# A change to a kernel

A Trainium2 kernel in Tile. Each change is traced through the code before it is run; then its result is given, and at the end why.

## The inputs

From the reference program:

~~~python
D_MODEL = 1024
BATCH = 1
SEQ = 1024
DEPTH = 1
EPS = 1e-6
A_WIDTH = 768
A_GROUPS = 4
A_GROUP_DIM = A_WIDTH // A_GROUPS
CHUNK = 128
B_PATTERNS = ((128, 1), (512, 4), (2048, 16))
B_GROUPS = len(B_PATTERNS)
B_HEADS_PER_GROUP = 4
B_HEADS = B_GROUPS * B_HEADS_PER_GROUP
B_HEAD_DIM = 64
B_QKV_WIDTH = B_HEADS * B_HEAD_DIM
B_OUT_WIDTH = B_HEADS_PER_GROUP * B_HEAD_DIM
BLOCK = 128
MEM_LEN = 256
M_HEADS = 4
M_HEAD_DIM = 128
M_WIDTH = M_HEADS * M_HEAD_DIM
N_BRANCHES = 3
REL_BUCKETS = 32
REL_MAX_DISTANCE = 2048
IN_SIZES = (A_WIDTH, A_WIDTH, A_WIDTH,
            B_QKV_WIDTH, B_QKV_WIDTH, B_QKV_WIDTH, B_OUT_WIDTH,
            M_WIDTH, M_WIDTH,
            N_BRANCHES * D_MODEL)
IN_TOTAL = sum(IN_SIZES)
kernel_name = "hybrid_sgu_dilated_memory_block"
_first_inputs = setup_inputs
_narrow_inputs = setup_inputs
~~~

The reference program's inputs, by name, type and shape:

~~~text
x: float32 [1, 1024, 1024]
mem: float32 [1, 256, 1024]
norm_w: float32 [1024]
w_in: float32 [1024, 8960]
gate_b: float32 [3, 1024]
a_v_norm_w: float32 [768]
a_v_norm_b: float32 [768]
a_spatial_w: float32 [4, 128, 128]
a_spatial_b: float32 [4, 128]
b_q_norm_w: float32 [64]
b_k_norm_w: float32 [64]
rel_bias: float32 [32, 12]
mem_norm_w: float32 [1024]
m_w_kv: float32 [1024, 1024]
m_q_norm_w: float32 [128]
m_k_norm_w: float32 [128]
proj_a: float32 [768, 1024]
proj_b: float32 [256, 1024]
proj_m: float32 [512, 1024]
w_out: float32 [1024, 1024]
~~~

## The kernel

This version passes the check below. Parts that the changes do not touch are left out, as marked.

~~~python
import math
from collections import deque
from contextlib import ExitStack
import numpy as np
import concourse.bass as bass
import concourse.tile as tile
from concourse import mybir
from concourse.masks import make_identity
from concourse._compat import with_exitstack
F32 = mybir.dt.float32
F32R = mybir.dt.float32r
I32 = mybir.dt.int32
AF = mybir.ActivationFunctionType
ALU = mybir.AluOpType
AX = mybir.AxisListType
PSUM = bass.MemoryType.PSUM
DRAM = bass.MemoryType.DRAM
P = 128
D = 1024
S = 1024
KT = D // P
EPS = 1e-6
NEG = -1e30
DIL = (1, 4, 16)
MEM = 256
AW = 768
PW = 384
WW = 512
PAIRS = 21
# ... lines 30 to 52 left out
):
    nc = tc.nc
    V, A, G, T = nc.vector, nc.scalar, nc.gpsimd, nc.tensor
    const = ctx.enter_context(tc.tile_pool(name="const", bufs=1))
    small = ctx.enter_context(tc.tile_pool(name="small", bufs=3))
    wpool = ctx.enter_context(tc.tile_pool(name="wpool", bufs=1))
    ps = ctx.enter_context(tc.tile_pool(name="ps", bufs=2, space=PSUM))
    dram = ctx.enter_context(tc.tile_pool(name="dram", bufs=1, space=DRAM))
    hstack = ExitStack()
    hpool = hstack.enter_context(tc.tile_pool(name="hpool", bufs=1))
    ident = const.tile([P, P], F32, name="ident")
    make_identity(nc, ident)
    ones = const.tile([P, P], F32, name="ones")
    V.memset(ones, 1.0)
    eps_c = const.tile([P, 1], F32, name="eps_c")
    V.memset(eps_c, EPS)
    warm = const.tile([P, 1], F32, name="warm")
    A.activation(out=warm, in_=eps_c, func=AF.Sqrt)
    colt = const.tile([P, 32], F32, name="colt")
# ... lines 72 to 74 left out
    wq8 = const.tile([P, 1], F32, name="wq8")
    gb = const.tile([P, 24], F32, name="gb")
    def load_consts():
        nc.sync.dma_start(out=colt, in_=cols)
        V.tensor_single_scalar(out=wq8, in_=colt[:, 16:17], scalar=0.125, op=ALU.mult)
        nc.sync.dma_start(out=gb, in_=gate_b)
        V.tensor_single_scalar(out=gb, in_=gb, scalar=0.5, op=ALU.mult)
    hh = hpool.tile([P, KT, S], F32R, name="hh")
    hl = hpool.tile([P, KT, S], F32R, name="hl")
    pages = []
    def page(shape, name, dtype=F32, tag="pg", **kw):
        return pages[-1].tile(shape, dtype, name=name, tag=tag, **kw)
    def rsqrt(a, n, scale):
        V.tensor_scalar(out=a, in0=a, scalar1=scale, scalar2=EPS, op0=ALU.mult, op1=ALU.add)
        y = small.tile([P, 32], F32, name="rs_y", tag="rs_y")[:, :n]
        t = small.tile([P, 32], F32, name="rs_t", tag="rs_t")[:, :n]
        V.tensor_single_scalar(out=y.bitcast(I32), in_=a.bitcast(I32), scalar=1, op=ALU.logical_shift_right)
        V.tensor_scalar(out=y.bitcast(I32), in0=y.bitcast(I32), scalar1=-1.0,
                        scalar2=float(0x5F3759DF), op0=ALU.mult, op1=ALU.add)
        for it in range(3):
            V.tensor_tensor(out=t, in0=y, in1=y, op=ALU.mult)
            V.tensor_tensor(out=t, in0=t, in1=a, op=ALU.mult)
            V.tensor_scalar(out=t, in0=t, scalar1=-0.5, scalar2=1.5, op0=ALU.mult, op1=ALU.add)
            V.tensor_tensor(out=a if it == 2 else y, in0=y, in1=t, op=ALU.mult)
    def split(hi, lo, y):
        A.copy(out=hi, in_=y)
        V.tensor_tensor(out=lo, in0=y, in1=hi.bitcast(F32), op=ALU.subtract)
    def raw(src, n, name):
        st = wpool.tile([P, WW], F32, name=f"ws_{name}", tag="ws", bufs=4)[:, :n]
        nc.sync.dma_start(out=st, in_=src)
        return st
    def parts(st, n, name):
        hi = wpool.tile([P, WW], F32R, name=f"wh_{name}", tag="wh", bufs=9)[:, :n]
        lo = wpool.tile([P, WW], F32R, name=f"wl_{name}", tag="wl", bufs=9)[:, :n]
        split(hi, lo, st)
        return hi, lo
    def piece(src, n, name):
        return parts(raw(src, n, name), n, name)
    def block(src, n, name):
        return [piece(src[:, k * n:(k + 1) * n], n, f"{name}_{k}") for k in range(KT)]
    def mm3(o, ah, al, bh, bl, first, last):
        T.matmul(o, lhsT=ah, rhs=bh, start=first, stop=False)
        T.matmul(o, lhsT=ah, rhs=bl, start=False, stop=False)
        T.matmul(o, lhsT=al, rhs=bh, start=False, stop=last)
    def load_cols(src, cw, name):
        n = cw // P
        kp = KT // n
        xs = []
        for i in range(n):
            xp = page([P, kp, cw], f"xs_{name}{i}")
            nc.sync.dma_start(out=xp, in_=src[:, i * kp * cw:(i + 1) * kp * cw].rearrange("p (k t) -> p k t", t=cw))
            xs.append(xp)
        return xs
    def squares(xs, cw, name, eng, levels=1):
        n = cw // P
        kp = KT // n
# ... lines 131 to 137 left out
        eng.tensor_tensor(out=s, in0=s, in1=sqs[1], op=ALU.add)
# ... lines 139 to 142 left out
    def sum_squares(sm, cw, name):
        s, m = sm
        pt = ps.tile([P, 512], F32, name=f"np_{name}", tag="tr")[:, :cw]
        for k in range(m):
            T.matmul(pt, lhsT=ones, rhs=s[:, k, :], start=k == 0, stop=k == m - 1)
        return pt
# ... lines 149 to 151 left out
        A.activation(out=rs, in_=pt, func=AF.Sqrt, scale=1.0 / D, bias=eps_c)
        V.reciprocal(out=rs, in_=rs)
# ... lines 154 to 163 left out
    def tok(ap3, k, g, j):
        d = DIL[g]
        if d == 1:
            return ap3[:, k, j * P:(j + 1) * P]
        if d == 4:
            r, b = divmod(j, 2)
            return ap3[:, k, 512 * b:512 * (b + 1)].rearrange("p (i r) -> p r i", r=4)[:, r, :]
        return ap3[:, k, :].rearrange("p (i r) -> p r i", r=8)[:, j, :]
    class Unit:
        pass
    scr_q = dram.tile([S, 512], F32, name="scr_q")
    mss = [const.tile([P, 16], F32, name=f"mss{hp}") for hp in range(2)]
    cstack = ExitStack()
    cpool = cstack.enter_context(tc.tile_pool(name="cpool", bufs=1, side="right"))
    th_ = [cpool.tile([P, 4, 512], F32R, name=f"th{w}") for w in range(4)]
    tl_ = [cpool.tile([P, 4, 512], F32R, name=f"tl{w}") for w in range(4)]
    with tc.tile_pool(name="spool", bufs=6, side="right") as spool:
# ... lines 181 to 183 left out
        def load_x(i):
            o = sum(widths[:i]) * KT
            xcs.append(load_cols(xT[:, o:o + widths[i] * KT], widths[i], f"x{i}"))
        sq_ = {}
        def square_x(i):
            sq_[i] = squares(xcs[i], widths[i], f"x{i}", G if i else V, 1 if i else 2)
        sm_ = {}
        def sum_x(i):
            sm_[i] = sum_squares(sq_[i], widths[i], f"x{i}")
        def norm_x(i):
            def dst(k0):
                if i < 2:
                    return tuple(h[:, k0:k0 + 4, 512 * i:512 * i + P] for h in (hh, hl))
                return tuple(h[:, k0:k0 + 4, :].rearrange("p k (b t) -> p k b t", b=2)[:, :, :, (i - 1) * P:i * P]
                             for h in (hh, hl))
            normalize(xcs[i], sm_[i], nw, dst, widths[i], f"x{i}", tag="rs", bufs=2)
# ... lines 200 to 212 left out
        def proj_mq(j, between=None):
            pt = ps.tile([P, 512], F32, name=f"pq_{j}", tag="pj", bufs=4)
            for k in range(KT):
                if k == 5 and between is not None:
                    sum_x(between)
                mm3(pt, tok(hh, k, 0, j), tok(hl, k, 0, j), wq_[k][0], wq_[k][1], k == 0, k == KT - 1)
            n = page([P, 512], f"qnat{j}", tag="qn", bufs=2)
            jk = page([P, P], f"qjk{j}", tag="jk", bufs=2)
            A.copy(out=n, in_=pt)
            for hd in range(4):
                A.activation(out=jk, in_=pt[:, hd * P:(hd + 1) * P], func=AF.Square,
                             accum_out=mss[hd // 2][:, 2 * j + hd % 2:2 * j + hd % 2 + 1])
            A.dma_start(out=scr_q[j * P:(j + 1) * P, :], in_=n)
# ... lines 226 to 259 left out
        proj_mq(7)
        pages.pop()
    scr_us = [dram.tile([P, S], F32, name=f"scr_us{i}") for i in range(6)]
    scr_zm = [dram.tile([P, S], F32, name=f"scr_zm{i}") for i in range(4)]
    scr_zb = [dram.tile([P, S], F32, name=f"scr_zb{i}") for i in range(2)]
    scr_g = [[dram.tile([P, S], F32, name=f"scr_g{br}{dt}") for dt in range(KT)] for br in range(3)]
    pairs = ([("u", i) for i in range(6)] + [("m", i) for i in range(2)] + [("b", 0)]
             + [("g", br, dt) for br in (1, 2, 0) for dt in range(0, KT, 2)])
    h11 = (hh[:, 0:4, 0:512], hl[:, 0:4, 0:512])
    h21 = (hh[:, 4:8, 0:512], hl[:, 4:8, 0:512])
    h22 = (hh[:, 4:8, 512:S], hl[:, 4:8, 512:S])
    rights = [h11, h21, (th_[1], tl_[1]), (th_[2], tl_[2]), (th_[0], tl_[0]), (th_[3], tl_[3]), h22]
    with tc.tile_pool(name="tpool", bufs=1, side="right") as tp:
        prepared = deque()
        steps = deque()
        def prep(i):
            w = {}
            def load(q):
                src = w_t[i][:, q * 512:(q + 1) * 512]
                if i % 2 == 0:
                    return raw(src, 512, f"t{i}{q}")
                st = tp.tile([P, 512], F32, name=f"wr_{i}{q}", tag="wr", bufs=4)
                nc.sync.dma_start(out=st, in_=src)
                return st
            def loads():
                w[11], w[12], w[21], w[22] = load(0), load(3), load(1), load(2)
            def out(st, q):
                prepared.append(parts(st, 512, f"t{i}_{q}"))
            def s1():
                w["s"] = tp.tile([P, 512], F32, name=f"s1_{i}", tag="s1")
                V.tensor_tensor(out=w["s"], in0=w[21], in1=w[22], op=ALU.add)
                V.tensor_tensor(out=w[21], in0=w[11], in1=w[21], op=ALU.subtract)
                V.tensor_tensor(out=w[11], in0=w["s"], in1=w[11], op=ALU.subtract)
                out(w[11], 1)
            def s6():
                V.tensor_tensor(out=w[12], in0=w[12], in1=w[11], op=ALU.subtract)
                out(w[12], 6)
            def first():
                out(w[11], 0)
            steps.extend([loads, first, lambda: out(w[12], 2), s1, lambda: out(w[21], 3), lambda: out(w["s"], 4),
                          lambda: out(w[22], 5), s6])
        def silu2(z, o, name):
            th = tp.tile([P, 512], F32, name=f"th_{name}", tag="th")
            A.activation(out=th, in_=z, func=AF.Tanh, scale=0.5)
            V.scalar_tensor_tensor(out=o, in0=th, scalar=1.0, in1=z, op0=ALU.add, op1=ALU.mult)
        def finish(kind, o, q, name):
            d = o[q // 2][:, 512 * (q % 2):512 * (q % 2) + 512]
            if kind[0] == "g":
                col = kind[1] * KT + kind[2] + q // 2
                A.activation(out=d, in_=d, func=AF.Tanh, scale=0.5, bias=gb[:, col:col + 1])
            elif kind[0] == "u" and q < 2:
                A.activation(out=d, in_=d, func=AF.Gelu)
            else:
                silu2(d, d, name)
            if kind[0] == "u" and q in (1, 2):
# ... lines 315 to 319 left out
        LOOK = 5
        for _ in range(LOOK + 1):
            steps.popleft()()
        for i, kind in enumerate(pairs):
            o = [tp.tile([P, S], F32, name=f"o{i}{c}", tag="o", bufs=3) for c in range(2)]
            sa, sab, sc_ = (tp.tile([P, 512], F32, name=f"s{c}{i}", tag=f"s{c}") for c in ("a", "ab", "c"))
            quarter = lambda q: o[q // 2][:, 512 * (q % 2):512 * (q % 2) + 512]
            def add(q, psum, s):
                V.tensor_tensor(out=quarter(q), in0=psum, in1=s, op=ALU.add)
                finish(kind, o, q, f"{i}{q}")
            for q in range(7):
# ... lines 331 to 335 left out
                acc = ps.tile([P, 512], F32, name=f"t{i}_{q}", tag="pj", bufs=4)
# ... lines 337 to 362 left out
    ypool = rstack.enter_context(tc.tile_pool(name="ypool", bufs=10, side="right"))
    pages.append(ypool)
    tab = const.tile([33, 12], F32, name="tab")
    scr_b = [dram.tile([4, P * PW], F32, name=f"scr_b{g}") for g in range(3)]
    ohs = []
    def bias_load():
        V.memset(tab[32:33, :], NEG)
        nc.sync.dma_start(out=tab[0:32, :], in_=rel)
        for g in range(3):
            ohs.append(page([33, PW], f"oh{g}"))
            nc.sync.dma_start(out=ohs[g], in_=onehot[:, g, :])
    def bias_rows(g):
        pb = ps.tile([P, 512], F32, name=f"pb{g}", tag="tr")
        T.matmul(pb[0:4, :PW], lhsT=tab[:, 4 * g:4 * g + 4], rhs=ohs[g], start=True, stop=True)
        br = page([4, PW], f"br{g}")
        V.tensor_copy(out=br, in_=pb[0:4, :PW])
        A.dma_start(out=scr_b[g].rearrange("h (q c) -> h q c", c=PW),
                    in_=br.unsqueeze(1).to_broadcast([4, P, PW]))
    att = ExitStack()
    ap_ = att.enter_context(tc.tile_pool(name="att", bufs=2, side="right"))
    oscr = [[dram.tile([S, 132], F32, name=f"oscr{g}{hp}") for hp in range(2)] for g in range(3)]
    queue = deque()
    pace = [0.0, 0.0]
    def spread(slots):
        pace[0], pace[1] = len(queue) / slots, 0.0
    def drain():
        while queue:
            queue.popleft()()
    def pump():
        pace[1] += pace[0]
        while pace[1] > 0.999 and queue:
            queue.popleft()()
            pace[1] -= 1.0
    def schedule(tiles, lags):
        stages = [f() for f in tiles]
        return [[stages[t - lags[q]][q] for q in range(len(lags) - 1, -1, -1) if 0 <= t - lags[q] < len(tiles)]
                for t in range(len(tiles) + lags[-1])]
    def stream(tiles, lags, start=(), wait=0):
        queue.extend(start)
        queue.extend([lambda: None] * wait)
        for step in schedule(tiles, lags):
            queue.extend(step)
    def proj_b(g, hp):
# ... lines 406 to 408 left out
        u.ss = small.tile([P, 32], F32, name=f"ss{g}{hp}", tag="ss")
        w = block(w_b[2 * g + hp], PW, f"b{g}{hp}")
        spread(64)
        for j in range(8):
            pt = ps.tile([P, 512], F32, name=f"pb_{g}{hp}{j}", tag="pj", bufs=4)
# ... lines 414 to 416 left out
            n = ap_.tile([P, 256], F32, name=f"nat_{g}{hp}{j}", tag="nat", bufs=11)
# ... lines 418 to 420 left out
            sq = ap_.tile([P, 256], F32, name=f"sq_{g}{hp}{j}", tag="sq")
# ... lines 422 to 431 left out
    def att_b_begin(u):
        g, hp = u.g, u.hp
        rsqrt(u.ss, 32, 1.0 / 64)
        u.bias = ap_.tile([P, 2, 256], F32, name=f"bias{g}{hp}", tag="bias")
        v = scr_b[g][2 * hp:2 * hp + 2, 127:127 + P * 383].rearrange("h (q c) -> q h c", c=383)
        c0 = 0 if g < 2 else 128
        G.dma_start(out=u.bias[:, :, c0:256], in_=v[:, :, c0:256])
    def att_b(u, j):
        g, hp = u.g, u.hp
        nm = f"{g}{hp}{j}"
        split = g < 2
        kc = (j % 4) * P
        prev = (g == 0 and j > 0) or (g == 1 and j % 2 == 1)
        nk = 2 if prev else 1
        W = nk * P
        c = Unit()
        def pn():
            n3 = u.nat[j].rearrange("p (a b) -> p a b", b=64)
            G.tensor_tensor(out=n3, in0=n3, in1=u.ss[:, 4 * j:4 * j + 4].unsqueeze(2).to_broadcast([P, 4, 64]),
                            op=ALU.mult)
        def s0():
            pt = ps.tile([P, 512], F32, name=f"qkt_{nm}", tag="tr")
            T.transpose(pt[:, 0:128], u.nat[j][:, 0:128], ident)
            T.transpose(pt[:, 128:256], u.nat[j][:, 128:256], ident)
            if j % 4 == 0:
                u.prev = getattr(u, "cur", None)
                u.cur = (ap_.tile([P, 512], F32R, name=f"kh_{nm}", tag="kh"),
                         ap_.tile([P, 512], F32R, name=f"kl_{nm}", tag="kl") if split else None)
            c.prev, (c.kh, c.kl) = u.prev, u.cur
            c.qh = qh = ap_.tile([P, 256], F32R, name=f"qh_{nm}", tag="qh", bufs=3)[:, :P]
            kh = c.kh[:, kc:kc + P]
            if split:
                c.ql = ap_.tile([P, 256], F32R, name=f"ql_{nm}", tag="ql", bufs=3)[:, :P]
# ... lines 465 to 473 left out
        def s1():
            c.pr = pr = ap_.tile([P, 2, 256], F32, name=f"pr_{nm}", tag="pr", bufs=4)
            c.ob = ob = ap_.tile([P, 132], F32, name=f"ob_{nm}", tag="ob", bufs=5)
            ng = small.tile([P, 2], F32, name=f"ng_{nm}", tag="ng")
            scs = []
            for e in range(2):
                r = slice(64 * e, 64 * e + 64)
                sc = ps.tile([P, 512], F32, name=f"sc_{nm}{e}", tag="sc")[:, :W]
                if not split:
                    T.matmul(sc, lhsT=c.qh[r].bitcast(F32), rhs=c.kh[r, kc:kc + P].bitcast(F32),
                             start=True, stop=True)
                elif prev and j % 4 == 0:
                    ph, pl = c.prev
                    mm3(sc[:, 0:128], c.qh[r], c.ql[r], ph[r, 384:512], pl[r, 384:512], True, True)
                    mm3(sc[:, 128:256], c.qh[r], c.ql[r], c.kh[r, 0:128], c.kl[r, 0:128], True, True)
                else:
                    ks = slice(kc - (nk - 1) * P, kc + P)
                    mm3(sc, c.qh[r], c.ql[r], c.kh[r, ks], c.kl[r, ks], True, True)
                scs.append(sc)
            for e in range(2):
                V.tensor_tensor_reduce(out=pr[:, e, :W], in0=scs[e], in1=u.bias[:, e, 256 - W:256], op0=ALU.add,
                                       op1=ALU.max, scale=1.0, scalar=-3e38, accum_out=ob[:, 128 + e:129 + e])
            V.tensor_single_scalar(out=ng, in_=ob[:, 128:130], scalar=-1.0, op=ALU.mult)
            for e in range(2):
                A.activation(out=pr[:, e, :W], in_=pr[:, e, :W], func=AF.Exp, bias=ng[:, e:e + 1],
                             accum_out=ob[:, 130 + e:131 + e])
        def s2():
            p2 = ps.tile([P, 512], F32, name=f"pt_{nm}", tag="tr")
            c.ph = ap_.tile([P, 512], F32R, name=f"pTh_{nm}", tag="pTh")
            c.pl = ap_.tile([P, 512], F32R, name=f"pTl_{nm}", tag="pTl")
            for b in range(nk):
                for e in range(2):
                    i = 2 * b + e
                    T.transpose(p2[:, i * P:(i + 1) * P], c.pr[:, e, b * P:(b + 1) * P], ident)
            A.copy(out=c.ph[:, :2 * W], in_=p2[:, :2 * W])
            V.tensor_tensor(out=c.pl[:, :2 * W], in0=p2[:, :2 * W], in1=c.ph[:, :2 * W].bitcast(F32),
                            op=ALU.subtract)
        def s3():
            po = ps.tile([P, 512], F32, name=f"po_{nm}", tag="tr")
# ... lines 513 to 526 left out
    def combine(yb, j):
        c = Unit()
        def load():
            c.cb = cb = page([P, 3, 2, 132], f"cb{j}")
            for hp in range(2):
                nc.sync.dma_start(out=cb[:, 0, hp, :], in_=oscr[0][hp][j * P:(j + 1) * P, :])
                v1 = oscr[1][hp].rearrange("(r i) c -> i r c", r=4)
                v2 = oscr[2][hp].rearrange("(r i) c -> i r c", r=8)
                nc.sync.dma_start(out=cb[:, 1, hp, :], in_=v1[32 * j:32 * j + 32])
                nc.sync.dma_start(out=cb[:, 2, hp, :], in_=v2[16 * j:16 * j + 16])
        def weights():
            cb = c.cb
            mx = small.tile([P, 4], F32, name=f"mx{j}", tag="mx")
            c.ew = ew = small.tile([P, 3, 2, 2], F32, name=f"ew{j}", tag="ew")
            dn = small.tile([P, 3, 2, 2], F32, name=f"dn{j}", tag="dn")
# ... lines 542 to 552 left out
        def sums():
            cb = c.cb
            for g in range(3):
                o4 = cb[:, g, :, 0:128].rearrange("p h (e d) -> p h e d", e=2)
                (V if g else G).tensor_tensor(out=o4, in0=o4, in1=c.ew[:, g].unsqueeze(3).to_broadcast([P, 2, 2, 64]),
                                              op=ALU.mult)
            ys = cb[:, 0, :, 0:128]
            V.tensor_tensor(out=ys, in0=ys, in1=cb[:, 1, :, 0:128], op=ALU.add)
            V.tensor_tensor(out=ys, in0=ys, in1=cb[:, 2, :, 0:128], op=ALU.add)
        def turn():
            pt = ps.tile([P, 512], F32, name=f"yt{j}", tag="tr")
            for hp in range(2):
                T.transpose(pt[:, hp * P:(hp + 1) * P], c.cb[:, 0, hp, 0:128], ident)
            for hp in range(2):
                A.copy(out=yb[hp][:, j * P:(j + 1) * P], in_=pt[:, hp * P:(hp + 1) * P])
        return load, weights, sums, turn
    MSC = 1.0 / math.sqrt(128.0)
    def kv_m(mh, ml):
        us = []
        ss = small.tile([P, 32], F32, name="kss", tag="ss")
        nat = []
        def project(w, b, name):
            pt = ps.tile([P, 512], F32, name=f"{name}{b}", tag="pj", bufs=4)
            for k in range(KT):
                c = slice(b * P, (b + 1) * P)
                mm3(pt, mh[k // 4][:, k % 4, c], ml[k // 4][:, k % 4, c], w[k][0], w[k][1], k == 0, k == KT - 1)
                pump()
            return pt
        w = block(w_kv[0], 512, "kvk")
        for b in range(2):
            pt = project(w, b, "pk")
            for hp in range(2):
                n = ap_.tile([P, 256], F32, name=f"knat_{hp}{b}", tag="nat", bufs=11)
                sq = ap_.tile([P, 256], F32, name=f"ksq_{hp}{b}", tag="sq")
# ... lines 587 to 599 left out
        for b in range(2):
            pt = project(w, b, "pv")
            v = ap_.tile([P, 512], F32, name=f"mv_{b}", tag="mv")
# ... lines 603 to 605 left out
        for hp in range(2):
# ... lines 607 to 610 left out
            u.kh = ap_.tile([P, 2, 256], F32R, name=f"mkh{hp}", tag="kh")
            u.kl = ap_.tile([P, 2, 256], F32R, name=f"mkl{hp}", tag="kl")
            for b in range(2):
                pt = ps.tile([P, 512], F32, name=f"kt_{hp}{b}", tag="tr")[:, :256]
# ... lines 615 to 623 left out
    def att_m(u, j):
# ... lines 625 to 627 left out
        def pl():
            c.nat = ap_.tile([P, 256], F32, name=f"mnat_{hp}{j}", tag="nat", bufs=11)
            nc.sync.dma_start(out=c.nat, in_=scr_q[j * P:(j + 1) * P, 256 * hp:256 * hp + 256])
        def pn():
            n3 = c.nat.rearrange("p (a b) -> p a b", b=128)
            G.tensor_tensor(out=n3, in0=n3, in1=u.ss[:, 2 * j:2 * j + 2].unsqueeze(2).to_broadcast([P, 2, 128]),
                            op=ALU.mult)
        def s0():
            pt = ps.tile([P, 512], F32, name=f"qt_{nm}", tag="tr")[:, :256]
            for e in range(2):
                T.transpose(pt[:, e * P:(e + 1) * P], c.nat[:, e * P:(e + 1) * P], ident)
            c.qh = ap_.tile([P, 256], F32R, name=f"qh_{nm}", tag="qh", bufs=3)
            c.ql = ap_.tile([P, 256], F32R, name=f"ql_{nm}", tag="ql", bufs=3)
            A.activation(out=c.qh, in_=pt, func=AF.Copy, scale=wmq)
            V.scalar_tensor_tensor(out=c.ql, in0=pt, scalar=wmq, in1=c.qh.bitcast(F32),
                                   op0=ALU.mult, op1=ALU.subtract)
        def s1():
            c.pr = pr = ap_.tile([P, 2, 256], F32, name=f"pr_{nm}", tag="pr", bufs=4)
            st = small.tile([P, 4], F32, name=f"st_{nm}", tag="st")
            for e in range(2):
                sc = ps.tile([P, 512], F32, name=f"sc_{nm}{e}", tag="sc")[:, :256]
                r = slice(e * P, (e + 1) * P)
                mm3(sc, c.qh[:, r], c.ql[:, r], u.kh[:, e, :], u.kl[:, e, :], True, True)
                V.tensor_reduce(out=st[:, e:e + 1], in_=sc, op=ALU.max, axis=AX.X)
                V.tensor_single_scalar(out=st[:, e:e + 1], in_=st[:, e:e + 1], scalar=-MSC, op=ALU.mult)
                A.activation(out=pr[:, e, :], in_=sc, func=AF.Exp, bias=st[:, e:e + 1], scale=MSC,
                             accum_out=st[:, 2 + e:3 + e])
            V.reciprocal(out=st[:, 2:4], in_=st[:, 2:4])
            G.tensor_tensor(out=pr, in0=pr, in1=st[:, 2:4].unsqueeze(2).to_broadcast([P, 2, 256]), op=ALU.mult)
        def s2():
            p2 = ps.tile([P, 512], F32, name=f"pt_{nm}", tag="tr")
            c.pT = ap_.tile([P, 512], F32, name=f"pT_{nm}", tag="pTh" if j % 2 else "pTl")
            for b in range(2):
                for e in range(2):
                    i = 2 * b + e
                    T.transpose(p2[:, i * P:(i + 1) * P], c.pr[:, e, b * P:(b + 1) * P], ident)
            (A.copy if j % 2 else V.tensor_copy)(out=c.pT, in_=p2)
        def s3():
            po = ps.tile([P, 512], F32, name=f"po_{nm}", tag="tr")[:, :256]
            for e in range(2):
                for b in range(2):
                    i = 2 * b + e
                    T.matmul(po[:, e * P:(e + 1) * P], lhsT=u.v[b][:, e * P:(e + 1) * P],
                             rhs=c.pT[:, i * P:(i + 1) * P], start=b == 0, stop=b == 1)
            for e in range(2):
                V.tensor_copy(out=u.y[e][:, j * P:(j + 1) * P], in_=po[:, e * P:(e + 1) * P])
# ... lines 674 to 691 left out
    scr_v = dram.tile([S, AW], F32, name="scr_v")
    def load_page(src, name):
        t = page([P, S], name)
        nc.sync.dma_start(out=t, in_=src)
        return t
    def z_mul(y, z):
        for i in range(2):
            t = slice(512 * i, 512 * i + 512)
            V.scalar_tensor_tensor(out=y[:, t], in0=z[:, t], scalar=0.5, in1=y[:, t], op0=ALU.mult, op1=ALU.mult)
# ... lines 701 to 703 left out
    def start_m(u):
        u.y = [page([P, S], f"ym{u.hp}{e}") for e in range(2)]
    def load_z(key, src):
        zs[key] = [load_page(t, f"z{key}{e}") for e, t in enumerate(src)]
    cs = schedule([(lambda j=j: combine(yb, j)) for j in range(8)], (0, 2, 3, 5))
# ... lines 709 to 717 left out
    queue.extend(lambda hp=hp: rsqrt(mss[hp], 16, 1.0 / 128) for hp in range(2))
# ... lines 719 to 722 left out
    LATE = 13
    spread(8 * LATE)
    ybs, yms = [], []
    def split_pages(y, name):
        h, l = page([P, S], f"{name}h", F32R), page([P, S], f"{name}l", F32R)
        split(h, l, y)
        return h, l
    VV = []
    def load_v(i):
        VV.append(page([P, KT, P], f"VV{i}"))
        nc.sync.dma_start(out=VV[i], in_=scr_v[:, i * P:(i + 1) * P].rearrange("(j p) c -> p j c", p=P))
    n = 0
    for hb in range(2):
        w = block(w_av[hb], PW, f"av{hb}")
        for j in range(8):
            if n == LATE:
                drain()
                att.close()
                t2 = rstack.enter_context(tc.tile_pool(name="t2", bufs=13, side="right"))
                pages.append(t2)
                for i in range(3):
                    load_v(i)
                early = [load_page(scr_g[1][dt], f"tg1{dt}") for dt in range(2)]
                ybs = [split_pages(yb[e], f"yb{e}") for e in range(2)]
            n += 1
            pt = ps.tile([P, 512], F32, name=f"pa{hb}{j}", tag="pj", bufs=4)[:, :PW]
            for k in range(KT):
                mm3(pt, tok(hh, k, 0, j), tok(hl, k, 0, j), w[k][0], w[k][1], k == 0, k == KT - 1)
                pump()
            vst = ap_.tile([P, 512], F32, name=f"vst{hb}{j}", tag="bias")[:, :PW] if n <= LATE else \
                page([P, PW], f"vst{hb}{j}")
            A.copy(out=vst, in_=pt)
            A.dma_start(out=scr_v[j * P:(j + 1) * P, hb * PW:(hb + 1) * PW], in_=vst)
    hstack.close()
    t1 = ctx.enter_context(tc.tile_pool(name="t1", bufs=1))
    def p1(shape, name, tag, bufs):
        return t1.tile(shape, F32, name=name, tag=tag, bufs=bufs)
    merged = [p1([P, S], f"merged{dt}", "mg", 8) for dt in range(KT)]
    mhl = [None] * KT
    def gates(br, wp, nk, ys):
        ahead = deque()
        def prepare(dt):
            if br == 1 and early:
                tg = early.pop(0)
            else:
                tg = p1([P, S], f"tg{br}{dt}", "tg", 3)
                nc.sync.dma_start(out=tg, in_=scr_g[br][dt])
            wk_ = []
            for k0 in range(0, nk, 4):
                n = min(4, nk - k0)
                ph, pl = piece(wp[dt][:, k0 * P:(k0 + n) * P], n * P, f"p{br}{dt}{k0}")
                wk_ += [(ph[:, c * P:(c + 1) * P], pl[:, c * P:(c + 1) * P]) for c in range(n)]
            ahead.append((tg, wk_))
        prepare(0)
        for dt in range(KT):
            if dt + 1 < KT:
                prepare(dt + 1)
            tg, wk_ = ahead.popleft()
            for i in range(2):
                t = slice(512 * i, 512 * i + 512)
                pp = ps.tile([P, 512], F32, name=f"pp{br}{dt}{i}", tag="pj", bufs=4)
                for k in range(nk):
                    mm3(pp, wk_[k][0], wk_[k][1], ys[k][0][:, t], ys[k][1][:, t], k == 0, k == nk - 1)
                    pump()
                m = merged[dt][:, t]
                if br == 1:
                    V.scalar_tensor_tensor(out=m, in0=tg[:, t], scalar=1.0, in1=pp, op0=ALU.add, op1=ALU.mult)
                else:
                    V.scalar_tensor_tensor(out=tg[:, t], in0=tg[:, t], scalar=1.0, in1=pp, op0=ALU.add, op1=ALU.mult)
                    (G if br else V).tensor_tensor(out=m, in0=m, in1=tg[:, t], op=ALU.add)
            if br == 0:
                mhl[dt] = hi, lo = mpage(f"mh{dt}"), mpage(f"ml{dt}")
                A.activation(out=hi, in_=merged[dt], func=AF.Copy, scale=0.5)
                V.scalar_tensor_tensor(out=lo, in0=merged[dt], scalar=0.5, in1=hi.bitcast(F32),
                                       op0=ALU.mult, op1=ALU.subtract)
    def a_parts(i):
        if i % 3 == 1:
            return [(0, 64, i // 3 * 2), (64, P, i // 3 * 2 + 1)]
        return [(0, P, i * P // 192)]
    spw = p1([P, 4, P], "spw", "spw", 1)
    nc.sync.dma_start(out=spw, in_=sp_w)
    bsb = p1([P, 4 * P], "bsb", "xr", 3)
    nc.sync.dma_start(out=bsb, in_=sp_b.rearrange("g t -> (g t)").partition_broadcast(P))
    off = p1([P, 6, P], "off", "off", 1)
    for g in range(4):
        G.affine_select(out=spw[:, g, :], in_=spw[:, g, :], pattern=[[1, P]], compare_op=ALU.is_ge,
                        fill=0.0, base=0, channel_multiplier=-1)
    mv = small.tile([P, KT, 2], F32, name="mv")
    bst = p1([P, KT, 6, 6], "bst", "bst", 1)
    rs = small.tile([P, 32], F32, name="lrs", tag="ss")
    yas = []
    def offsets():
        prs = ps.tile([P, 512], F32, name="prs", tag="tr")
        T.matmul(prs, lhsT=ones, rhs=spw.rearrange("p g t -> p (g t)"), start=True, stop=True)
        for i in range(6):
            for a, b, g in a_parts(i):
                V.scalar_tensor_tensor(out=off[a:b, i, :], in0=prs[a:b, g * P:(g + 1) * P], scalar=lnb[a:b, i:i + 1],
                                       in1=bsb[a:b, g * P:(g + 1) * P], op0=ALU.mult, op1=ALU.add)
    def gelu(i, h):
        h = range(4 * h, 4 * h + 4)
        A.activation(out=VV[i][:, h[0]:h[0] + 4, :], in_=VV[i][:, h[0]:h[0] + 4, :], func=AF.Gelu)
        for j in h:
            V.bn_stats(out=bst[:, j, i, :], in_=VV[i][:, j, :])
    def stats():
        for j in range(8):
            V.bn_aggr(out=mv[:, j, :], in_=bst[:, j, :, :])
        V.tensor_copy(out=rs[:, :8], in_=mv[:, :, 1])
        rsqrt(rs[:, :8], 8, 1.0)
        V.scalar_tensor_tensor(out=rs[:, 8:16], in0=mv[:, :, 0], scalar=-1.0, in1=rs[:, :8], op0=ALU.mult, op1=ALU.mult)
    def vhat(i):
        for j in range(8):
            A.activation(out=VV[i][:, j, :], in_=VV[i][:, j, :], func=AF.Identity, scale=rs[:, j:j + 1],
                         bias=rs[:, 8 + j:9 + j])
    def spatial(i):
        c = Unit()
        def load():
            c.us = p1([P, S], f"us{i}", "us", 2)
            nc.sync.dma_start(out=c.us, in_=scr_us[i])
            vhat(i)
        def half(h):
# ... lines 843 to 845 left out
            pm = ps.tile([P, 512], F32, name=f"mx{i}{h}", tag="sc")
# ... lines 847 to 859 left out
    def ym_split(i):
        y = mu[i // 2].y[i % 2]
        yms.append(split_m(y, f"ym{i}"))
    def split_m(y, name):
        h, l = (ypool.tile([P, S], F32R, name=f"{name}{c}", tag="pg") for c in "hl")
        split(h, l, y)
        return h, l
    for i in range(4):
        queue.append(lambda i=i: ym_split(i))
    for i in range(6):
        if i < 3:
            queue.append(lambda i=i: load_v(i + 3))
        queue.extend([lambda i=i, h=h: gelu(i, h) for h in range(2)])
    queue.extend([offsets, stats])
    stream([(lambda i=i: spatial(i)) for i in range(6)], (0, 1, 2))
    spread(92)
    gates(1, w_pb, 2, ybs)
    gates(2, w_pm, 4, yms)
    drain()
    mcount = [0]
    def mpage(name):
        mcount[0] += 1
        return (ypool if mcount[0] <= 10 else t2).tile([P, S], F32R, name=name, tag="pg")
    gates(0, w_pa, 6, yas)
    off = 0
    for bi, n in enumerate((384, 384, 256)):
        w = block(w_o[:, off * KT:(off + n) * KT], n, f"o{bi}")
        for j in range(8):
            xr = p1([P, 512], f"xr{bi}{j}", "xr", 3)[:, :n]
            nc.sync.dma_start(out=xr, in_=x[j * P:(j + 1) * P, off:off + n])
            pt = ps.tile([P, 512], F32, name=f"pout{bi}{j}", tag="pj", bufs=4)[:, :n]
            for k in range(KT):
                mm3(pt, mhl[k][0][:, j * P:(j + 1) * P], mhl[k][1][:, j * P:(j + 1) * P], w[k][0], w[k][1],
                    k == 0, k == KT - 1)
            V.tensor_tensor(out=xr, in0=pt, in1=xr, op=ALU.add)
            nc.sync.dma_start(out=out[j * P:(j + 1) * P, off:off + n], in_=xr)
        off += n
    rstack.close()
def _onehot():
    c = np.arange(PW)
    step = 255 - c
    oh = np.zeros((33, 3, PW), np.float32)
    for g, d in enumerate(DIL):
        ok = (step >= 0) & (step <= 128)
        if d == 16:
            ok &= step % 2 == 0
        dist = np.maximum(step, 0) * (d if d < 16 else 8)
        df = np.maximum(dist, 1).astype(np.float32)
        large = 16 + (np.log(df / np.float32(16)) / np.float32(math.log(2048 / 16)) * np.float32(16)).astype(np.int32)
        bucket = np.where(dist < 16, dist, np.minimum(large, 31))
        oh[np.where(ok, bucket, 32), g, c] = 1.0
    return oh
def _tiles(w):
    n = w.shape[1]
    return np.ascontiguousarray(w.reshape(-1, P, n).transpose(1, 0, 2).reshape(P, -1))
def kernel(**inputs):
# ... lines 916 to 922 left out
        w, np.cumsum([768, 768, 768, 768, 768, 768, 256, 512, 512]).tolist(), axis=1)
    pair = lambda a, u: a[:, u * 128:(u + 1) * 128]
    w_b = np.stack([_tiles(np.concatenate([pair(bq, u), pair(bk, u), pair(bv, u)], 1)) for u in range(6)])
    kv = i["m_w_kv"]
    w_kv = np.stack([_tiles(kv[:, :512]), _tiles(kv[:, 512:])])
    w_av = np.stack([_tiles(av[:, :384]), _tiles(av[:, 384:])])
    ct = lambda a: [a[:, c:c + 128] for c in range(0, a.shape[1], 128)]
    g3 = [gt[:, c * 1024:(c + 1) * 1024] for c in range(3)]
    seq = [t for uz in zip(ct(au), ct(az)) for t in uz] + ct(mz) + ct(bz) + ct(g3[1]) + ct(g3[2]) + ct(g3[0])
    quad = lambda a: a.reshape(4, P, P).transpose(1, 0, 2).reshape(P, 512)
    w_t = np.stack([np.concatenate([quad(seq[c][:512]), quad(seq[c + 1][:512]), quad(seq[c + 1][512:]),
                                    quad(seq[c][512:])], 1) for c in range(0, len(seq), 2)])
    pj = lambda a: np.stack([_tiles(t) for t in ct(a)])
    wo = i["w_out"]
    w_o = np.concatenate([_tiles(wo[:, 0:384]), _tiles(wo[:, 384:768]), _tiles(wo[:, 768:1024])], 1)
    col = lambda a: a.reshape(-1, P).T
    twice = lambda a: np.concatenate([a, a])[:, None]
    cols = np.concatenate([col(i["norm_w"]), col(i["mem_norm_w"]), twice(i["b_q_norm_w"]), twice(i["b_k_norm_w"]),
                           i["m_q_norm_w"][:, None], i["m_k_norm_w"][:, None],
                           col(i["a_v_norm_w"]), col(i["a_v_norm_b"])], 1)
    xt, mt = i["x"][0].T, i["mem"][0].T
    arrays = {
        "xT": np.concatenate([_tiles(t) for t in [xt[:, 0:128], xt[:, 512:640]] + [
            np.concatenate([xt[:, a:a + 128], xt[:, a + 512:a + 640]], 1) for a in (128, 256, 384)]], 1),
        "x": i["x"][0], "memT": np.concatenate([_tiles(mt[:, :128]), _tiles(mt[:, 128:])], 1),
        "w_b": w_b, "w_mq": _tiles(mq), "w_kv": w_kv, "w_av": w_av, "w_t": w_t,
        "w_pm": pj(i["proj_m"]), "w_pb": pj(i["proj_b"]), "w_pa": pj(i["proj_a"]), "w_o": w_o,
        "cols": cols, "gate_b": col(i["gate_b"].reshape(-1)),
        "sp_w": i["a_spatial_w"].transpose(2, 0, 1), "sp_b": i["a_spatial_b"],
# ... lines 952 to 955 left out
    for name, a in arrays.items():
        a = np.ascontiguousarray(a)
        feeds[f"in_{name}"] = a
        args.append(nc.dram_tensor(f"in_{name}", a.shape, _mybir.dt.from_np(a.dtype), kind="ExternalInput").ap())
    args.append(nc.dram_tensor("out_0", (S, D), _mybir.dt.float32, kind="ExternalOutput").ap())
# ... lines 961 to 965 left out
~~~

## The check

Each version is built for the chip and then run in the instruction-level simulator with its race detector on. The run must end, and the outputs must be finite and agree with the reference within bounds. A version can fail by a data race, a semaphore race, a deadlock, NaN or inf, wrong values, a read of memory that it has not written, or a refusal by the build. The simulator fills memory that was never written with NaN and refuses most reads of bytes that still belong to an earlier tile. Tile gives a tile its slot at its first write; tiles of one tag take their slots in the order in which the code first writes them, while other ready work may be reordered; a deadlock over slots is found when the kernel is built. The race detector takes semaphore waits and drains, with what follows from them, as order. Queue order serves between TensorE's matmuls and transposes, except in the row-tile case below; on another engine it does not order a compute instruction's write after an earlier compute instruction's read, whatever the distance. It also counts as data races, when nothing orders them, two engines on one PSUM bank and 32-partition quadrant, reads included; two matmuls from different row tiles of one tiling mode into one bank and quadrant; and two Pool instructions in which different Q7 cores both read or both write the same 16 partitions, the cores being counted from each operand's start partition. A wait on an engine's compute instruction covers its earlier compute instructions. Most reads of SBUF or PSUM bytes last written under another tensor's name are refused, padding included.

## Change 1, to the kernel above

~~~diff
--- before.py
+++ after.py
@@ -259,6 +259,21 @@
         proj_mq(3)
         proj_mq(7)
         pages.pop()
+    def prepare_left(load, extra, ready):
+        w = {}
+        def loads():
+            w[11], w[12], w[21], w[22] = load(0), load(3), load(1), load(2)
+        def s2():
+            w["s"] = extra()
+            V.tensor_tensor(out=w["s"], in0=w[21], in1=w[22], op=ALU.add)
+            V.tensor_tensor(out=w[21], in0=w[11], in1=w[21], op=ALU.subtract)
+            V.tensor_tensor(out=w[11], in0=w["s"], in1=w[11], op=ALU.subtract)
+            ready(w[11], 2)
+        def s6():
+            V.tensor_tensor(out=w[12], in0=w[12], in1=w[11], op=ALU.subtract)
+            ready(w[12], 6)
+        return [loads, lambda: ready(w[11], 0), lambda: ready(w[12], 1), s2, lambda: ready(w[21], 3),
+                lambda: ready(w["s"], 4), lambda: ready(w[22], 5), s6]
     scr_us = [dram.tile([P, S], F32, name=f"scr_us{i}") for i in range(6)]
     scr_zm = [dram.tile([P, S], F32, name=f"scr_zm{i}") for i in range(4)]
     scr_zb = [dram.tile([P, S], F32, name=f"scr_zb{i}") for i in range(2)]
@@ -272,8 +287,7 @@
     with tc.tile_pool(name="tpool", bufs=1, side="right") as tp:
         prepared = deque()
         steps = deque()
-        def prep(i):
-            w = {}
+        def load_t(i):
             def load(q):
                 src = w_t[i][:, q * 512:(q + 1) * 512]
                 if i % 2 == 0:
@@ -281,23 +295,10 @@
                 st = tp.tile([P, 512], F32, name=f"wr_{i}{q}", tag="wr", bufs=4)
                 nc.sync.dma_start(out=st, in_=src)
                 return st
-            def loads():
-                w[11], w[12], w[21], w[22] = load(0), load(3), load(1), load(2)
-            def out(st, q):
-                prepared.append(parts(st, 512, f"t{i}_{q}"))
-            def s1():
-                w["s"] = tp.tile([P, 512], F32, name=f"s1_{i}", tag="s1")
-                V.tensor_tensor(out=w["s"], in0=w[21], in1=w[22], op=ALU.add)
-                V.tensor_tensor(out=w[21], in0=w[11], in1=w[21], op=ALU.subtract)
-                V.tensor_tensor(out=w[11], in0=w["s"], in1=w[11], op=ALU.subtract)
-                out(w[11], 1)
-            def s6():
-                V.tensor_tensor(out=w[12], in0=w[12], in1=w[11], op=ALU.subtract)
-                out(w[12], 6)
-            def first():
-                out(w[11], 0)
-            steps.extend([loads, first, lambda: out(w[12], 2), s1, lambda: out(w[21], 3), lambda: out(w["s"], 4),
-                          lambda: out(w[22], 5), s6])
+            return load
+        def prep(i):
+            steps.extend(prepare_left(load_t(i), lambda: tp.tile([P, 512], F32, name=f"s1_{i}", tag="s1"),
+                                      lambda st, q: prepared.append(parts(st, 512, f"t{i}_{q}"))))
         def silu2(z, o, name):
             th = tp.tile([P, 512], F32, name=f"th_{name}", tag="th")
             A.activation(out=th, in_=z, func=AF.Tanh, scale=0.5)
@@ -754,18 +755,19 @@
             A.copy(out=vst, in_=pt)
             A.dma_start(out=scr_v[j * P:(j + 1) * P, hb * PW:(hb + 1) * PW], in_=vst)
     hstack.close()
-    t1 = ctx.enter_context(tc.tile_pool(name="t1", bufs=1))
-    def p1(shape, name, tag, bufs):
-        return t1.tile(shape, F32, name=name, tag=tag, bufs=bufs)
-    merged = [p1([P, S], f"merged{dt}", "mg", 8) for dt in range(KT)]
-    mhl = [None] * KT
-    def gates(br, wp, nk, ys):
+    tm = ctx.enter_context(tc.tile_pool(name="tm", bufs=1))
+    astack = ExitStack()
+    t1 = astack.enter_context(tc.tile_pool(name="t1", bufs=1))
+    def p1(shape, name, tag, bufs, pool=None, dtype=F32):
+        return (pool or t1).tile(shape, dtype, name=name, tag=tag, bufs=bufs)
+    merged = [p1([P, S], f"merged{dt}", "mg", 8, tm) for dt in range(KT)]
+    def gates(br, wp, nk, ys, order=tuple(range(KT)), done=None):
         ahead = deque()
         def prepare(dt):
             if br == 1 and early:
                 tg = early.pop(0)
             else:
-                tg = p1([P, S], f"tg{br}{dt}", "tg", 3)
+                tg = p1([P, S], f"tg{br}{dt}", "tg", 3, tm)
                 nc.sync.dma_start(out=tg, in_=scr_g[br][dt])
             wk_ = []
             for k0 in range(0, nk, 4):
@@ -773,10 +775,10 @@
                 ph, pl = piece(wp[dt][:, k0 * P:(k0 + n) * P], n * P, f"p{br}{dt}{k0}")
                 wk_ += [(ph[:, c * P:(c + 1) * P], pl[:, c * P:(c + 1) * P]) for c in range(n)]
             ahead.append((tg, wk_))
-        prepare(0)
-        for dt in range(KT):
-            if dt + 1 < KT:
-                prepare(dt + 1)
+        prepare(order[0])
+        for n, dt in enumerate(order):
+            if n + 1 < KT:
+                prepare(order[n + 1])
             tg, wk_ = ahead.popleft()
             for i in range(2):
                 t = slice(512 * i, 512 * i + 512)
@@ -789,19 +791,16 @@
                     V.scalar_tensor_tensor(out=m, in0=tg[:, t], scalar=1.0, in1=pp, op0=ALU.add, op1=ALU.mult)
                 else:
                     V.scalar_tensor_tensor(out=tg[:, t], in0=tg[:, t], scalar=1.0, in1=pp, op0=ALU.add, op1=ALU.mult)
-                    (G if br else V).tensor_tensor(out=m, in0=m, in1=tg[:, t], op=ALU.add)
-            if br == 0:
-                mhl[dt] = hi, lo = mpage(f"mh{dt}"), mpage(f"ml{dt}")
-                A.activation(out=hi, in_=merged[dt], func=AF.Copy, scale=0.5)
-                V.scalar_tensor_tensor(out=lo, in0=merged[dt], scalar=0.5, in1=hi.bitcast(F32),
-                                       op0=ALU.mult, op1=ALU.subtract)
+                    (V if (br, dt) == (0, 7) else G).tensor_tensor(out=m, in0=m, in1=tg[:, t], op=ALU.add)
+            if done is not None:
+                done(dt)
     def a_parts(i):
         if i % 3 == 1:
             return [(0, 64, i // 3 * 2), (64, P, i // 3 * 2 + 1)]
         return [(0, P, i * P // 192)]
     spw = p1([P, 4, P], "spw", "spw", 1)
     nc.sync.dma_start(out=spw, in_=sp_w)
-    bsb = p1([P, 4 * P], "bsb", "xr", 3)
+    bsb = p1([P, 4 * P], "bsb", "mt", 2)
     nc.sync.dma_start(out=bsb, in_=sp_b.rearrange("g t -> (g t)").partition_broadcast(P))
     off = p1([P, 6, P], "off", "off", 1)
     for g in range(4):
@@ -876,24 +875,130 @@
     gates(1, w_pb, 2, ybs)
     gates(2, w_pm, 4, yms)
     drain()
-    mcount = [0]
-    def mpage(name):
-        mcount[0] += 1
-        return (ypool if mcount[0] <= 10 else t2).tile([P, S], F32R, name=name, tag="pg")
-    gates(0, w_pa, 6, yas)
-    off = 0
-    for bi, n in enumerate((384, 384, 256)):
-        w = block(w_o[:, off * KT:(off + n) * KT], n, f"o{bi}")
-        for j in range(8):
-            xr = p1([P, 512], f"xr{bi}{j}", "xr", 3)[:, :n]
-            nc.sync.dma_start(out=xr, in_=x[j * P:(j + 1) * P, off:off + n])
-            pt = ps.tile([P, 512], F32, name=f"pout{bi}{j}", tag="pj", bufs=4)[:, :n]
-            for k in range(KT):
-                mm3(pt, mhl[k][0][:, j * P:(j + 1) * P], mhl[k][1][:, j * P:(j + 1) * P], w[k][0], w[k][1],
-                    k == 0, k == KT - 1)
-            V.tensor_tensor(out=xr, in0=pt, in1=xr, op=ALU.add)
-            nc.sync.dma_start(out=out[j * P:(j + 1) * P, off:off + n], in_=xr)
-        off += n
+    astack.close()
+    tq = ctx.enter_context(tc.tile_pool(name="tq", bufs=1))
+    places = ([lambda n: ypool.tile([P, 2, 512], F32R, name=n, tag="pg")] * 10
+              + [lambda n: p1([P, 2, 512], n, "pg", 3, tq, F32R)] * 3
+              + [lambda n: t2.tile([P, 2, 512], F32R, name=n, tag="pg")]
+              + [lambda n: p1([P, 2, 512], n, "mg", 8, tm, F32R)] * 4
+              + [lambda n: t2.tile([P, 2, 512], F32R, name=n, tag="pg")] * 10)
+    spare = ([lambda n: t2.tile([P, 2, 512], F32R, name=n, tag="pg")] * 2
+             + [lambda n: p1([P, 2, 512], n, "mg", 8, tm, F32R)] * 2
+             + [lambda n: p1([P, 2, 512], n, "tg", 3, tm, F32R)])
+    right_o = {}
+    late = deque()
+    left_o = {}
+    osteps = {}
+    def half_split(y, name):
+        t = places.pop(0)(name)
+        A.activation(out=t[:, 0, :], in_=y, func=AF.Copy, scale=0.5)
+        V.scalar_tensor_tensor(out=t[:, 1, :], in0=y, scalar=0.5, in1=t[:, 0, :].bitcast(F32),
+                               op0=ALU.mult, op1=ALU.subtract)
+        return t
+    def right_sums(dt):
+        if dt < 4:
+            return
+        k = dt - 4
+        b11, b12 = merged[k][:, 0:512], merged[k][:, 512:S]
+        b21, b22 = merged[dt][:, 0:512], merged[dt][:, 512:S]
+        eng = G if k < 3 else V
+        for q, b in ((0, b11), (1, b21)):
+            right_o[q, k] = half_split(b, f"ro{q}{k}")
+        eng.tensor_tensor(out=b11, in0=b12, in1=b11, op=ALU.subtract)
+        eng.tensor_tensor(out=b12, in0=b22, in1=b12, op=ALU.subtract)
+        right_o[6, k] = half_split(b22, f"ro6{k}")
+        eng.tensor_tensor(out=b22, in0=b22, in1=b11, op=ALU.subtract)
+        eng.tensor_tensor(out=b21, in0=b21, in1=b22, op=ALU.subtract)
+        late.extend((q, k, b) for q, b in ((2, b22), (3, b12), (4, b11), (5, b21)))
+        if k < 2:
+            right_late(4)
+        elif k == 2:
+            right_late(1)
+    def right_late(n):
+        for _ in range(n):
+            q, k, b = late.popleft()
+            right_o[q, k] = half_split(b, f"ro{q}{k}")
+    def left_o_steps(c, kh):
+        def load(q):
+            src = w_o[c, kh][:, q * 512:(q + 1) * 512]
+            if kh == 0:
+                return raw(src, 512, f"o{c}{kh}{q}")
+            st = p1([P, 512], f"wr_o{c}{kh}{q}", "wr", 4, tq)
+            nc.sync.dma_start(out=st, in_=src)
+            return st
+        def ready(st, q):
+            n = 2 * q + kh
+            if n < 9:
+                left_o[q, kh] = parts(st, 512, f"o{c}{kh}{q}")
+            else:
+                t = spare[n - 9](f"wo{c}{kh}{q}")
+                split(t[:, 0, :], t[:, 1, :], st)
+                left_o[q, kh] = (t[:, 0, :], t[:, 1, :])
+        return prepare_left(load, lambda: p1([P, 512], f"so{c}{kh}", "s1", 2, tq), ready)
+    def next_steps(c, q):
+        for kh in range(2):
+            osteps[c][kh][q]()
+    def begin(c):
+        osteps[c] = [left_o_steps(c, kh) for kh in range(2)]
+        next_steps(c, 0)
+    def merged_done(dt):
+        right_sums(dt)
+        if dt == 3:
+            begin(0)
+            for q in range(1, 4):
+                next_steps(0, q)
+    gates(0, w_pa, 6, yas, (0, 4, 1, 5, 2, 6, 3, 7), merged_done)
+    late = deque(sorted(late))
+    right_late(len(late))
+    done = 3
+    for c in range(2):
+        for j in range(4):
+            xr = p1([P, 2, 512], f"xr{c}{j}", "tg", 3, tm)
+            for h in range(2):
+                nc.sync.dma_start(out=xr[:, h, :], in_=x[512 * h + j * P:512 * h + (j + 1) * P, 512 * c:512 * c + 512])
+            sm = p1([P, 4, 256], f"sm{c}{j}", "mg", 8, tm)
+            sa, sab, s7 = sm[:, 0, :], sm[:, 1, :], sm[:, 2, :]
+            t = slice(j * P, (j + 1) * P)
+            def add(o, a, b):
+                V.tensor_tensor(out=o, in0=a, in1=b, op=ALU.add)
+            def gadd(o, b):
+                G.tensor_tensor(out=o, in0=o, in1=b, op=ALU.add)
+            for q in range(7):
+                if c == 0 and j == 0:
+                    while done < min(q + 3, 7):
+                        done += 1
+                        next_steps(0, done)
+                acc = ps.tile([P, 512], F32, name=f"po{c}{j}{q}", tag="pj", bufs=4)[:, :256]
+                for k in range(4):
+                    r, (lh, ll) = right_o[q, k], left_o[q, k // 2]
+                    w = slice(256 * (k % 2), 256 * (k % 2) + 256)
+                    mm3(acc, r[:, 0, t], r[:, 1, t], lh[:, w], ll[:, w], k == 0, k == 3)
+                if c == 0 and j == 3:
+                    if q == 0:
+                        begin(1)
+                    next_steps(1, q + 1)
+                o11, o21, o12, o22 = xr[:, 0, 0:256], xr[:, 0, 256:512], xr[:, 1, 0:256], xr[:, 1, 256:512]
+                if q == 0:
+                    A.copy(out=sa, in_=acc)
+                    gadd(o11, sa)
+                elif q == 1:
+                    add(o11, acc, o11)
+                elif q == 2:
+                    add(sab, acc, sa)
+                elif q == 3:
+                    add(s7, acc, sab)
+                    gadd(o22, s7)
+                    gadd(o21, s7)
+                elif q == 4:
+                    add(sab, acc, sab)
+                    add(o22, acc, o22)
+                    gadd(o12, sab)
+                elif q == 5:
+                    add(o21, acc, o21)
+                    nc.sync.dma_start(out=out[j * P:(j + 1) * P, 512 * c:512 * c + 512], in_=xr[:, 0, :])
+                else:
+                    add(o12, acc, o12)
+                    nc.sync.dma_start(out=out[512 + j * P:512 + (j + 1) * P, 512 * c:512 * c + 512], in_=xr[:, 1, :])
     rstack.close()
 def _onehot():
     c = np.arange(PW)
@@ -934,7 +1039,10 @@
                                     quad(seq[c][512:])], 1) for c in range(0, len(seq), 2)])
     pj = lambda a: np.stack([_tiles(t) for t in ct(a)])
     wo = i["w_out"]
-    w_o = np.concatenate([_tiles(wo[:, 0:384]), _tiles(wo[:, 384:768]), _tiles(wo[:, 768:1024])], 1)
+    quad_o = lambda k, c: wo[k:k + 256, c:c + 256].reshape(2, P, 256).transpose(1, 0, 2).reshape(P, 512)
+    w_o = np.stack([np.stack([np.concatenate([quad_o(256 * kh + 512 * kb, 512 * c + 256 * cb)
+                                              for kb, cb in ((0, 0), (0, 1), (1, 1), (1, 0))], 1)
+                              for kh in range(2)]) for c in range(2)])
     col = lambda a: a.reshape(-1, P).T
     twice = lambda a: np.concatenate([a, a])[:, None]
     cols = np.concatenate([col(i["norm_w"]), col(i["mem_norm_w"]), twice(i["b_q_norm_w"]), twice(i["b_k_norm_w"]),
~~~

### Trace

1. Hunks in order.
 - Hunk 1 adds `prepare_left(load, extra, ready)`: eight closures that form the Winograd left sums in place.
 - Hunks 2–3 rebuild `prep(i)` on it (tags "ws", "wr", "s1", `prepared`).
 - Hunk 4 splits pool `t1` into `tm` ("mg" 8, "tg" 3) and a closable `t1`. `gates` gains `order` and `done`; the merge add moves mostly to Pool; `bsb` moves from tag "xr" to "mt".
 - Hunk 5 closes `t1`, opens `tq` ("pg" 3, "wr" 4, "s1" 2), and replaces the output projection by seven products per 2x2 block, with tiles from `ypool`, `tq`, `t2`, `tm`, "wh"/"wl" and PSUM tag "pj".
 - Hunk 6 relays `w_o` on the host to [2, 2, 128, 2048].

2. Does the shared helper change the earlier phase? The old emission order was w11, w12, s1 (w11), w21, s, w22, s6. The new list is `[loads, ready(w[11], 0), ready(w[12], 1), s2, ...]`, the same order of tiles. The old labels for the second and third were 2 and 1, and here they only enter tile names, since `prepared.append` keeps order. The `LOOK` count still sees eight steps. Closed.

3. Host layout against the device blocks. `quad_o(256*kh + 512*kb, 512*c + 256*cb)` takes 256 rows by 256 columns and becomes [128, 512], with row tile k%2 at column 256*(k%2). Four of them give 2048 columns, in the order (kb,cb) = (0,0),(0,1),(1,1),(1,0). `loads` takes w11=load(0), w12=load(3), w21=load(1), w22=load(2): with A = W transposed these are (cb0,kb0), (cb0,kb1), (cb1,kb0), (cb1,kb1). The matmul uses `left_o[q, k // 2]` and `256 * (k % 2)`; for k=3, kh=1 and rows 256+128=384 = 3*128. This agrees with `merged[k]` and `merged[k+4]`.

4. Algebra of the seven products.
 - Left: S1=w21+w22, then w21=A11-A21=S3, w11=S1-A11=S2, w12=A12-S2=S4. q order: A11, A12, S2, S3, S1, A22, S4.
 - Right: q0=B11 and q1=B21 are split first. Then b11=B12-B11=T1, b12=B22-B12=T3, q6=B22 is split before b22=B22-T1=T2, and b21=B21-T2, which is minus T4. `late` maps 2→T2, 3→T3, 4→T1, 5→-T4.
 - Sums: o11=P0+P1. sab=P2+P0=U2, s7=P3+U2=U3. o22=U3+P4, o21=U3+P5 (the sign is already in q5), o12=(U2+P4)+P6. These are Winograd's four blocks.
 - Every right operand carries `scale=0.5`, so the product does once.
 - o11/o21 sit in `xr[:, 0]` (tokens jP), o12/o22 in `xr[:, 1]` (tokens 512+jP). The first store comes at q=5 after o21's last addition, the second at q=6 after o12's; o22 finished at q=4. Values close.

5. Order of producers. The gate order is (0,4,1,5,2,6,3,7); `right_sums(4)` runs when 0 and 4 exist, and `right_sums(7)` when 3 and 7 exist. In-place writes follow the reads in trace order, so Tile makes the WAR waits across ACT, Vector and Pool. `sorted(late)` compares (q, k, b) with (q, k) unique, so no AP is ever compared.

6. How many places are popped? k=0: 3+4=7. k=1: 7, total 14. k=2: 3+1=4, total 18. k=3: 3, total 21. The remaining late entries are three from k=2 and four from k=3: 28. The list holds 10+3+1+4+10=28. It ends exactly.

7. Can "mg" starve? Eight slots are held by `merged`. Places 15–18 (k=2) want four "mg" slots; merged 0, 4, 1 and 5 have had all their splits emitted by `right_late(4)` twice, so four come free. Afterwards merged 2, 6, 3 and 7 are released by the seven late splits. The projection asks in the order sm00, n=11, n=12, sm01, and sm02 waits only for sm00's adds. Permanent holders are 4+2, leaving two for `sm`. At c=0, j=3, q=5, the new n=11 follows the last matmul on the old one. No cycle.

8. "t2" pages: place 14 plus ten plus two spares makes 13 of `bufs=13`. The ten are wanted only at k=3, after the last gate matmul has been emitted, so `yas` pages can drain. Should place 14 find no free page, it waits for that matmul, and gate 7 needs neither it nor a later place. "ypool" gives ten of ten once `yms` drain. `half` is partly left out, so where `yas` live is not seen; either location only delays a split.

9. "wh"/"wl", nine slots. n = 2q+kh below 9 gives nine parts per c. At dt=3 six parts are taken; dt 7's two pieces were written before them, because `prepare(order[n + 1])` runs at the head of the iteration. n=9..13 use spare[0..4], a list of five. For c=1, `next_steps(1, q + 1)` follows q's matmul of j=3, so each pair reuses what that matmul frees. "ws" has four: the kh=0 loads of c=0, fully consumed in j=0. `done` runs 3 up to 7, and q=3 finds step 4 already issued at q=1. `tg` holds xr00, n13, xr01, then xr02 after xr00's stores. Closed.

10. Space in bytes, since it is tight. wpool 8192+18432+18432=45056; tm 32768+12288=45056; tq 12288+8192+4096=24576; ypool 40960; t2 53248: sum 208896. const with 32-byte padding: about 1536. Printed `small` tags times three: 384*3 + 96*3 + 192*3 = 2016. Total 212448 of about 212,800. It fits on the printed tags by about 400 bytes; unseen `small` tags exist or not in both versions. Against the old version: t1 was 32768+12288+6144+8192+2048+3072+1152=65664 plus an "mt" tag if `half` already had one; at 4096 that makes 69760, above the new 69632. The total does not show a refusal.

11. Operand legality. `gadd` and the Pool merge touch only `xr`, `sm`, `merged` and `tg`, all SBUF; the Trainium skill's PSUM page bars Pool from PSUM, and no `acc` is passed to it. `add` has one PSUM input. `acc` is [128, 256] fp32 = 1 KiB in one bank, with a single `start` per group. F32R operands are written as F32R by `half_split`, `parts` or `split`. DMAs touch SBUF and DRAM only.

12. Scope and lifetime. `off` is no longer rebound; `offsets` has run by the end of `drain()`. After `astack.close()` every `p1` call passes `tm` or `tq`. `mpage` and `mhl` have no remaining printed user. `bsb` under "mt" is written before any `half` and released after `offsets`, which is queued ahead of the stream; that tag's other users are left out.

13. Weighing. No read precedes its writer, the slot counts close exactly, and the algebra holds. The riskiest access is the F32R places in "mg" while `merged` still lives there; `if k < 2: right_late(4)` closes it by freeing four slots for four requests. Residual risk is the thin space margin and unseen tags. The forecast is a pass.

Verdict before the run: it passes the check (chance of passing: 83 in 100).

### Result

The version passed the check.

## Why change 1 passed

A near version deadlocked:

~~~text
DeadlockException: Deadlock detected!
Tile wr_o110_11581 (needed by I-11582, InstDMACopy from kernel.py::919) is waiting for a slot of tag 'wr' of pool 'tq' (bufs=4); all of that tag's slots are held by wr_o010_11037, wr_o011_11041, wr_o012_11043, wr_o013_11039.
Tile ws_p070_11047 (needed by I-11048, InstDMACopy from kernel.py::104) is waiting for a slot of tag 'ws' of pool 'wpool' (bufs=4); all of that tag's slots are held by ws_o000_11029, ws_o001_11033, ws_o002_11035, ws_o003_11031.
Tile so01_11125 (needed by I-11126, InstTensorTensor from kernel.py::268) is waiting for a slot of tag 's1' of pool 'tq' (bufs=1); all of that tag's slots are held by so00_11117.
[cut]
~~~

From that version to this one:

~~~diff
--- before.py
+++ after.py
@@ -887,4 +887,5 @@
              + [lambda n: p1([P, 2, 512], n, "tg", 3, tm, F32R)])
     right_o = {}
+    late = deque()
     left_o = {}
     osteps = {}
@@ -909,5 +910,12 @@
         eng.tensor_tensor(out=b22, in0=b22, in1=b11, op=ALU.subtract)
         eng.tensor_tensor(out=b21, in0=b21, in1=b22, op=ALU.subtract)
-        for q, b in ((2, b22), (3, b12), (4, b11), (5, b21)):
+        late.extend((q, k, b) for q, b in ((2, b22), (3, b12), (4, b11), (5, b21)))
+        if k < 2:
+            right_late(4)
+        elif k == 2:
+            right_late(1)
+    def right_late(n):
+        for _ in range(n):
+            q, k, b = late.popleft()
             right_o[q, k] = half_split(b, f"ro{q}{k}")
     def left_o_steps(c, kh):
@@ -927,5 +935,5 @@
                 split(t[:, 0, :], t[:, 1, :], st)
                 left_o[q, kh] = (t[:, 0, :], t[:, 1, :])
-        return prepare_left(load, lambda: p1([P, 512], f"so{c}{kh}", "s1", 1, tq), ready)
+        return prepare_left(load, lambda: p1([P, 512], f"so{c}{kh}", "s1", 2, tq), ready)
     def next_steps(c, q):
         for kh in range(2):
@@ -936,10 +944,11 @@
     def merged_done(dt):
         right_sums(dt)
-        if dt == 6:
+        if dt == 3:
             begin(0)
-        elif dt == 3:
             for q in range(1, 4):
                 next_steps(0, q)
     gates(0, w_pa, 6, yas, (0, 4, 1, 5, 2, 6, 3, 7), merged_done)
+    late = deque(sorted(late))
+    right_late(len(late))
     done = 3
     for c in range(2):
~~~

The easiest place to break was the order of first writes while the new left sums are prepared.

In the near version `begin(0)` ran at `dt == 6`, so the four loads `ws_o000` to `ws_o003` filled "ws" before `prepare` asked for the pieces of dt 7. The message shows `ws_p070` waiting on exactly these. Three of them are freed only after splits into "wh"/"wl" tiles that the code writes after those of dt 7, which need `ws_p070`. The fourth, `ws_o002` (w22), is freed by its split into a "t2" page (n=10), which the code writes after pages that need the merged block of dt 7. Now `if dt == 3:` runs `begin(0)` after that iteration has already prepared dt 7.

With "s1" at one slot, `so01` waits for `so00`. The last reader of `so00` is the q=4 split, whose "wh" tile (n=8) follows kh=1's q=2 tile (n=5). That tile needs w11, which is computed from `so01`: a second cycle. `"s1", 2, tq` gives each kh its own slot.

The line `wr_o110` waiting on `wr_o010` to `wr_o013` is likely a consequence: those loads are consumed by the steps that are stuck. The repair also defers right-hand splits through `late`; the printed part of the message names no right-hand tile, so it does not show whether that was needed.

The deciding rule, that tiles of one tag are first written in code order, comes from the check's text; the held slots come from the message. The near version built no program.

On a chip. No chip run of this version is shown, and a pass in the simulator leaves that open.

The trace in hindsight. The forecast was right. Step 9 decided the schedule half: `prepare(order[n + 1])` runs at the head of the iteration, so dt 7's pieces precede the six parts of c=0. It applied this to "wh"/"wl"; the same order protects "ws". "s1" and "wr" were listed in step 1 and entered the space sum, but no step tested them for a cycle, so the second risk was missed.

Step 1 is false in "Hunk 5 closes `t1`" and "Hunk 6 relays `w_o`": the diff has eight hunks, and these are the seventh and eighth. Its "Hunk 4" covers the fourth to the sixth: the merge add and the new tag of `bsb` are in the sixth.

The 28 places, the 13 "t2" pages and the margin of about 400 bytes recount correctly on the printed tags. Steps 8, 10 and 12 leaned on left-out lines of `half` or `small`; the pass settles them for this build.

To carry over. When in-place preparation steps for two halves are interleaved over shared tags, follow each slot holder to the split that frees it, and check that this split's own tile does not come, in its tag's order, after one that needs the waiting tile.
